# A change to a kernel

A Trainium2 kernel in raw Bass. Each change is traced through the code before it is run; then its result is given, and at the end why.

## The inputs

From the reference program:

~~~python
D_MODEL = 1024
BATCH = 1
SEQ = 512
DEPTH = 1
CHUNK = 64
N_PREV_CHUNKS = 8
HEAD_DIM = 64
N_HEADS_A = 8
REL_CLIP = 128
N_HEADS_B = 8
N_KV_B = 2
N_IDX_HEADS = 8
IDX_DIM = 64
TOPK_MAX = 256
Q_BLOCK = 128
ROPE_THETA = 500000.0
ROT_DIM = HEAD_DIM // 4
D_FF = 2816
EPS = 1e-6
WIDTH_A = N_HEADS_A * HEAD_DIM
WIDTH_B = N_HEADS_B * HEAD_DIM
WIDTH_KV_B = N_KV_B * HEAD_DIM
SPLIT_SIZES = (WIDTH_A, WIDTH_A, WIDTH_A,
               WIDTH_B, WIDTH_KV_B, WIDTH_KV_B,
               N_IDX_HEADS * IDX_DIM, IDX_DIM,
               N_IDX_HEADS,
               D_MODEL, D_MODEL)
D_IN = sum(SPLIT_SIZES)
N_MIXERS = 2
SB_HEADS = 16
SB_HEAD_DIM = D_MODEL // SB_HEADS
LRU_WIDTH = D_MODEL
LRU_BLOCKS = 16
LRU_BLOCK_W = LRU_WIDTH // LRU_BLOCKS
LRU_C = 8.0
CONV_W = 4
NORM_EPS = 1e-6
_drawn_inputs = setup_inputs
def setup_inputs(seed=0):
    out = dict(first_inputs(seed))
    for name, value in second_inputs(seed + 1).items():
        if name != "x":
            out[name + "_2"] = value
    return out
def setup_inputs(seed=0):
    import zlib
    import numpy as np
    out = dict(_drawn_inputs(seed))
    spreads = {}
    factors = {'n1_g': 4.362,
     'n2_g': 4.548,
     'rel_bias': 4.402,
     'n3_g': 6.512,
     'l0_ff1_norm_2': 6.249,
     'l0_mix_norm_2': 4.459,
     'l0_sb_q_norm_2': 8.0,
     'l0_sb_k_norm_2': 8.0,
     'l0_ff2_norm_2': 8.0}
    for name, (base, spread) in spreads.items():
        noise = np.random.default_rng([zlib.crc32(name.encode()), seed]).standard_normal(out[name].shape)
        drawn = base * np.exp(spread * noise) if base else spread * noise
        out[name] = __import__('jax').numpy.asarray(drawn.astype(out[name].dtype))
    for name, factor in factors.items():
        out[name] = (out[name] * factor).astype(out[name].dtype)
    return out
~~~

## The kernel

This version passes the check below. Parts that the changes do not touch are left out, as marked.

~~~python
from contextlib import ExitStack
import numpy as np
import concourse.bass as bass
from concourse import mybir
F32, F32R, BF16 = mybir.dt.float32, mybir.dt.float32r, mybir.dt.bfloat16
ACT, ALU = mybir.ActivationFunctionType, mybir.AluOpType
P = 128
TOK = 512
D = 1024
DT = D // P
FT = 2816 // P
QT = TOK // P
HD = 64
HEADS = 8
SB_HEADS = 16
# ... lines 16 to 18 left out
NSLOT = 4
AHEAD = 2
UK = 8
# ... lines 22 to 27 stand in the diff
U_GATE = U_PROJ + PROJ_UNITS
U_OUT = U_GATE + GATE_UNITS
U_FFN2 = U_OUT + OUT_UNITS
# ... lines 31 to 37 stand in the diff
S_START, S_FFN1, S_MIX1, S_FINAL, S_FFN3, S_MIX2 = range(6)
T_START, T_FFN1, T_MIX1, T_FINAL, T_FFN3, T_MIX2 = range(6)
G_FINAL = 6
FFN_STAT = [S_START, S_MIX1, S_FINAL, S_MIX2]
FFN_INPUT = [T_START, T_MIX1, T_FINAL, T_MIX2]
KI, QI, KB, VB, QB, QA, KA, VA = range(8)
PROJ = [(KI, 0)] + [(QI, t) for t in range(4)] + [(what, t) for t in range(4) for what in (QA, KA, VA)] + [
    (KB, 0), (VB, 0), (QB, 0), (QB, 1), (QB, 2), (QB, 3)]
PROJ_ALONE = 8
ROPE = [n for n, (what, _) in enumerate(PROJ) if what in (KI, QI, KB, QB)]
VALUES = [n for n, (what, _) in enumerate(PROJ) if what in (VA, VB)]
# ... lines 49 to 54 stand in the diff
INDEX_AT = [(2, 7), (3, 2), (3, 6), (4, 2), (4, 6), (5, 2), (5, 5), (6, 1), (6, 4), (6, 7), (7, 2), (7, 5)]
ROUNDS = TOPK // 8
TOP_EACH = 2
STEPS = [(0, i, c) for c in range(4) for i in range(QT)] + [(1, i, c) for i in range(QT) for c in range(4)]
# ... lines 59 to 63 left out
def filled(t):
    first = (len(PROJ) - PROJ_ALONE) * UK
# ... lines 66 to 72 left out
def turned_in(m):
    first = [PROJ_ALONE - 1] if m == 0 else []
# ... lines 75 to 83 left out
def build(nc, ctx, weights, consts, consts_b, ropes, rel, gain_cols, head_gains, x, out):
    size = {F32: 4, F32R: 4, BF16: 2}
    fixed = [(nc.sbuf_base + 63) // 64 * 64]
    def place(name, shape, dt=F32, where=fixed):
        tensor = nc.alloc_sbuf_tensor_at(name, shape, dt, offset=where[0])
        where[0] += (int(np.prod(shape[1:])) * size[dt] + 31) // 32 * 32
        assert where[0] <= nc.sbuf_usable_end
        return tensor
    const_b = place("const_b", [P, 2, P], BF16)
    ident_b, far_b = const_b[:, 0, :], const_b[:, 1, :]
    gains = place("gains", [P, 7, DT])
    head_gain = place("head_gain", [P, 4])
    eps_col = place("eps_col", [P, 1])
# ... lines 97 to 102 left out
    X = place("x_sb", [P, DT, TOK])
    xn_hi = place("xn_hi", [P, DT, TOK], F32R)
    xn_lo = place("xn_lo", [P, DT, TOK], F32R)
    raw = [place(f"raw{s}", [P, UK, P]) for s in range(NSLOT)]
    w_hi = [place(f"w_hi{s}", [P, UK, P], F32R) for s in range(NSLOT)]
    w_lo = [place(f"w_lo{s}", [P, UK, P], F32R) for s in range(NSLOT)]
    rstd = place("rstd", [P, TOK])
# ... lines 110 to 117 stand in the diff
    h_lo = place("h_lo", [P, FT, TOK], F32R, at)
# ... lines 119 to 125 stand in the diff
    va = place("va", [P, 2, QT, P], F32, at)
    bias = place("bias", [P, HEADS, TOK], F32, at)
# ... lines 128 to 132 left out
    at = [region + 25 * TOK * 4]
# ... lines 134 to 143 left out
    at = [region]
    gates = place("gates", [P, 2 * DT, TOK], F32, at)
    at = [region + 12 * TOK * 4]
    m_hi = place("m_hi", [P, DT, TOK], F32R, at)
# ... lines 148 to 165 stand in the diff
    qk_sq += [[place(f"k_sq_{part}", [P, TOK], F32R, at) for part in ("hi", "lo")]]
    PS = ctx.enter_context(nc.psum_tensor("ps", [P, 8, TOK], F32))
    ps_flat = PS[:, :, :].rearrange("p b n -> p (b n)")
    names = """hi_done lo_done unit_done consts_in to_round_in gains_in head_gains_in rope_in bias_in cols_ready
# ... lines 170 to 172 left out
        tables_scaled plain_made rope_sined rope_cosed rope_turned rope_added
        wi_made ki_twice wt_turned wt_copied v_made v_turned v_copied
# ... lines 175 to 183 stand in the diff
    def evacuated_1(n):
        what, t = PROJ[n]
        if n in ROPE:
            return S["rope_cosed"], ROPE.index(n) + 1
# ... lines 188 to 193 left out
        return S["gate_in"], n + PROJ_ALONE - len(PROJ) + 1
# ... lines 195 to 201 stand in the diff
    def _(sp):
        def load(u, s):
            sp.dma_start(raw[s][:, :, :], weights[u]).then_inc(raw_landed[s], 16)
        def load_next(turn, s):
            sp.wait_ge(S["lo_done"], NSLOT * turn + (s + 1 - NSLOT))
            load(NSLOT * turn + s, s)
        load(0, 0)
        sp.dma_start(gains[:, :, :], gain_cols).then_inc(S["gains_in"], 16)
        for k in range(DT):
            sp.dma_start(X[:, k, :], x[:, k, :]).then_inc(x_landed[k], 16)
            if k == 5:
# ... lines 213 to 219 stand in the diff
        with sp.Fori(1, U_PROJ // NSLOT) as it:
            for s in range(NSLOT):
                load_next(it, s)
        for n, (what, t) in enumerate(PROJ):
            sp.wait_ge(S["lo_done"], U_PROJ + n + 1 - NSLOT)
            s = (U_PROJ + n) % NSLOT
            sp.dma_start(raw[s][:, :, :], weights[U_PROJ + STORED[what] + t]).then_inc(raw_landed[s], 16)
# ... lines 227 to 237 stand in the diff
        sp.wait_ge(S["stored"], 16 * DT)
    @block.gpsimd
    def _(pool):
        def rest(turn, s):
            pool.wait_ge(S["hi_done"], NSLOT * turn + (s + 1))
            nc.gpsimd.tensor_tensor(w_lo[s][:, :, :], raw[s][:, :, :], w_hi[s][:, :, :].bitcast(F32),
                                    ALU.subtract).then_inc(S["lo_done"], 1)
# ... lines 245 to 250 left out
    def _(pe):
        def unit(u, s, outs, tiles, before=None, start=True, stop=True, part=None):
            k0, k1 = part or (0, len(tiles))
            if k0 == 0:
                pe.wait_ge(S["lo_done"], u + 1)
            for k in range(k0, k1):
                hi, lo = tiles[k]
                if before:
                    before(k)
                opens = start and (k == 0 or outs[k] != outs[k - 1])
                ends = stop and (k == len(tiles) - 1 or outs[k] != outs[k + 1])
                to = PS[:, outs[k], :]
                pe.matmul(to, w_hi[s][:, k, :], hi, start=opens, stop=False)
                pe.matmul(to, w_hi[s][:, k, :], lo, start=False, stop=False)
                last = pe.matmul(to, w_lo[s][:, k, :], hi, start=False, stop=ends)
            if k1 == len(tiles):
                last.then_inc(S["unit_done"], 1)
        xn = [(xn_hi[:, k, :], xn_lo[:, k, :]) for k in range(DT)]
        def mean_square(stat):
            pe.wait_ge(S["ssq_done"], DT * (stat + 1))
            pe.matmul(PS[:, mean_bank(stat), :], mean_all, ssq[:, :], start=True, stop=True)\
              .then_inc(S["ms_done"], 1)
        def first_unit_waits(t, stat):
            def before(k):
                if k == DT - 1 and stat != S_START:
                    mean_square(stat)
                    if stat == S_FINAL:
                        pe.wait_ge(S["ssq2_done"], DT)
                        pe.matmul(PS[:, 5, :], mean_all, scratch[:, 0, :], start=True, stop=True)\
                          .then_inc(S["ms2_done"], 1)
# ... lines 281 to 287 stand in the diff
                for g in range(2):
                    if n and isinstance(F, int):
                        bank_left(FFN_RES[n], 2 * j + g)
                    unit(u + g, (FFN_BASE[n] + 2 * j + g) % NSLOT, [2 * j + g] * UK, xn, before if g == 0 else None)
# ... lines 292 to 297 left out
            with pe.Fori(1, FT // 2) as it:
                for j in range(2):
                    pe.wait_ge(S["h_made"], 2 * it + (FT * n + j - 1))
                    tile(2 * it + j, j)
        def residual(u0, kinds, tiles, ready, freed, freed0):
            def body(it):
                for j in range(4):
                    pe.wait_ge(freed, 4 * it + (freed0 + j - 3))
# ... lines 306 to 313 left out
        def ffn_down(n):
            def ready(k):
# ... lines 316 to 334 left out
        def projection_1():
            for n in range(PROJ_ALONE):
# ... lines 337 to 341 left out
                for k in range(UK):
                    unit(u, u % NSLOT, [n % 4] * UK, xn, first_unit_waits(T_FFN1, S_FFN1) if n == 0 else None,
                         part=(k, k + 1))
# ... lines 345 to 382 left out
        def turn_weights(n):
            br, i, c = STEPS[n]
            for a in range(2):
# ... lines 386 to 388 left out
                for j in range(i + 1):
                    last = pe.transpose(PS[:, 6 + a, P * j:P * (j + 1)],
                                        scratch[:, 2 * (n % 2) + a, P * j:P * (j + 1)], ident)
                last.then_inc(S["p_turned"], 1)
        def weigh_values(n):
# ... lines 394 to 400 left out
            for j in range(i + 1):
                for a in range(2):
                    h = HEADS_OF[br][c][a]
                    cols, to = slice(HD * a, HD * a + HD), slice(HD * (h % 2), HD * (h % 2) + HD)
                    at = P * (e if br == 0 else h // 2)
                    v = va[:, c % 2, j, cols] if br == 0 else vb[:, j, cols]
                    last = pe.matmul(PS[to, group % 2, at:at + P], v, p_t[:, a, P * j:P * (j + 1)],
# ... lines 408 to 437 left out
        def mixer_out_1():
            pe.wait_ge(S["gate_in"], 2 * DT)
            pe.wait_ge(S["merged"], DT - 1)
            residual(U_OUT, [(0, DT)], [(m_hi[:, k, :], m_lo[:, k, :]) for k in range(DT)],
                     lambda k: pe.wait_ge(S["m_lo_done"], k + 1), S["x_updated"], DT * MIX_RES[0])
        def project(k0, k1):
            for g in range(k0, k1):
# ... lines 445 to 468 stand in the diff
            pe.matmul(out, a[0], b[1], start=False, stop=False, skip_group_check=True)
            return pe.matmul(out, a[1], b[0], start=False, stop=True, skip_group_check=True)
# ... lines 471 to 567 stand in the diff
        attention_1()
# ... lines 569 to 578 left out
    def _(act):
        def copy(dst, src):
            return nc.scalar.activation(dst, src, ACT.Copy)
        def round_weights(u, s, turn):
            act.wait_ge(raw_landed[s], 16 * turn + 16)
            if not (isinstance(u, int) and u < NSLOT):
                act.wait_ge(S["unit_done"], u + (1 - NSLOT))
            copy(w_hi[s][:, :, :], raw[s][:, :, :]).then_inc(S["hi_done"], 1)
        def ahead(u):
            if u + AHEAD < UNITS:
                round_weights(u + AHEAD, (u + AHEAD) % NSLOT, (u + AHEAD) // NSLOT)
# ... lines 590 to 683 left out
        def attention_1():
            for m in range(LAST_STEP + 1):
# ... lines 686 to 690 left out
                if m < len(STEPS):
                    W = P * (STEPS[m][1] + 1)
# ... lines 693 to 698 left out
                if 1 <= m <= len(STEPS):
                    W = P * (STEPS[m - 1][1] + 1)
                    if m >= 2:
                        act.wait_ge(S["pv_done"], m - 1)
                    for a in range(2):
                        act.wait_ge(S["p_turned"], 2 * m - 1 + a)
                        copy(p_t[:, a, 0:W], PS[:, 6 + a, 0:W]).then_inc(S["pt_copied"], 1)
                for n in turned_in(m):
                    copy_values(n)
        def merge():
# ... lines 709 to 713 left out
            for n in range(DT):
                ahead(U_GATE + 2 * DT + n)
                if n + 1 < DT:
                    sigmoids(n + 1)
# ... lines 718 to 724 stand in the diff
                  .then_inc(S["qk_sq_done"], 1)
                if t:
                    act.wait_ge(S["qk_ms"], 2 * t + c - 1)
                act.wait_ge(S["qk_sq_done"], 2 * t + c + 1)
# ... lines 729 to 749 stand in the diff
            act.preload_act_table_set("natural_log_exp_and_others")
            head_square(0, 0)
            head_square(0, 1)
# ... lines 753 to 765 stand in the diff
                act.wait_ge(S["e_done"], h + 1)
# ... lines 767 to 790 stand in the diff
            act.wait_ge(x_landed[k], 16)
# ... lines 792 to 814 left out
    def _(dve):
# ... lines 816 to 892 left out
        def update(k, bank, units, factor, r, t, stat, b):
            dve.wait_ge(S["unit_done"], units)
            nc.vector.scalar_tensor_tensor(X[:, k, :], PS[:, bank, :], factor, X[:, k, :],
                                           ALU.mult, ALU.add).then_inc(S["x_updated"], 1)
            if stat is not None:
                dve.wait_ge(S["x_updated"], k + (DT * r + 1))
                tail(k, b, t, stat)
        def evacuate(dst, bank, factor):
            if factor == 1.0:
                return multiply(dst, PS[:, bank, :], rstd[:, :])
            return scale_two(dst, PS[:, bank, :], factor, rstd[:, :])
# ... lines 904 to 959 left out
        def add_index(p):
            t, i = INDEX[p]
            W = P * (i + 1)
# ... lines 963 to 999 left out
        def add_bias(m):
            br, i, c = STEPS[m]
            W = P * (i + 1)
# ... lines 1003 to 1006 left out
            for a in range(2):
                add = bias[:, 2 * c + a, W - 1::-1] if br == 0 else mask[i][:, :]
# ... lines 1009 to 1014 left out
        def normalise(m):
            W = P * (STEPS[m][1] + 1)
# ... lines 1017 to 1025 left out
        def split_group(g):
            dve.wait_ge(S["o_hi_done"], g + 1)
            if g < QT:
                dst, hi, src = o_lo[0][:, g, :], o_hi[0][:, g, :], PS[:, g % 2, :]
            else:
                dst, hi = (part[1][:, :, P * (g - QT):P * (g - QT + 1)] for part in (o_lo, o_hi))
# ... lines 1032 to 1055 left out
        def merge():
            for n in range(DT):
                b = 4 * (n % 2)
                dve.wait_ge(S["unit_done"], U_GATE + 2 * DT + n + 1)
# ... lines 1060 to 1063 left out
                nc.vector.tensor_tensor(scratch[:, 5 + n % 2, :], scratch[:, 3, :], scratch[:, 4, :], ALU.add)\
                    .then_inc(S["merged"], 1)
                dve.wait_ge(S["m_hi_done"], n + 1)
# ... lines 1067 to 1082 stand in the diff
                                        ALU.subtract).then_inc(S["qk_sq_split"], 1)
            def head_norm(t, c):
                dve.wait_ge(S["qk_inv"], 2 * t + c + 1)
                hi, lo = (part[:, t % 2, :] for part in (sb_q, sb_k)[c])
                full = scratch[:, c, :]
                scale_two(full, full, head_gain[:, 2 + c:3 + c], scratch[:, 4 + c, :])\
                    .then_inc(S["qk_normed"], 1)
                dve.wait_ge(S["qk_normed"], 2 * t + c + 1)
# ... lines 1091 to 1166 stand in the diff
        dve.wait_ge(S["gains_in"], 16)
        for k in range(DT):
            split_input(k, T_START)
# ... lines 1170 to 1176 stand in the diff
        nc.vector.tensor_copy(head_gain[:, 3:4], head_gain[:, 1:2]).then_inc(S["cols_ready"], 1)
        ffn_up(0)
        residual(FFN_BASE[0] + UP_UNITS, len(DOWN), 0.5, FFN_RES[0], T_FFN1, S_FFN1)
# ... lines 1180 to 1184 left out
        residual(FFN_BASE[1] + UP_UNITS, len(DOWN), 0.5, FFN_RES[1], T_FINAL, S_FINAL)
        ffn_up(2)
        residual(FFN_BASE[2] + UP_UNITS, len(DOWN), 0.5, FFN_RES[2], T_FFN3, S_FFN3)
        mixer_2()
# ... lines 1189 to 1203 stand in the diff
    k, n = w.shape
# ... lines 1205 to 1210 left out
def _mixer_units(w_in, w_a, w_b, w_out):
    width = HEADS * HD
# ... lines 1213 to 1217 left out
    both = np.concatenate([_units(w_a), _units(w_b)], axis=2)
    gate = np.stack([_units(np.ascontiguousarray(ga)), _units(np.ascontiguousarray(gb))], axis=1)
    return proj + [gate.reshape(2 * DT, P, UK, P), both, _units(w_out)]
def _constants():
# ... lines 1222 to 1228 left out
    consts = np.stack([rows == cols, np.full((P, P), 1.0 / D), swap, head / HD, -1.0 * upto,
# ... lines 1230 to 1238 left out
def kernel(**inputs):
# ... lines 1240 to 1254 left out
    consts, consts_b, ropes = _constants()
# ... lines 1256 to 1274 left out
~~~

## The check

Each version is built for the chip and then run in the instruction-level simulator with its race detector on. The run must end, and the outputs must be finite and agree with the reference within bounds. A version can fail by a data race, a semaphore race, a deadlock, NaN or inf, wrong values, a read of memory that it has not written, or a refusal by the build. The simulator fills memory that was never written with NaN and refuses most reads of bytes that still belong to an earlier tile. The race detector takes semaphore waits and drains, with what follows from them, as order. Queue order serves between TensorE's matmuls and transposes, except in the row-tile case below; on another engine it does not order a compute instruction's write after an earlier compute instruction's read, whatever the distance. It also counts as data races, when nothing orders them, two engines on one PSUM bank and 32-partition quadrant, reads included; two matmuls from different row tiles of one tiling mode into one bank and quadrant; and two Pool instructions in which different Q7 cores both read or both write the same 16 partitions, the cores being counted from each operand's start partition. A wait on an engine's compute instruction covers its earlier compute instructions. Most reads of SBUF or PSUM bytes last written under another tensor's name are refused, padding included.

## Change 1, to the kernel above

~~~diff
--- before.py
+++ after.py
@@ -22,6 +22,7 @@
 DOWN = [(0, 8), (8, 16), (16, FT)]
 UP_UNITS, DOWN_UNITS = 2 * FT, len(DOWN) * DT
 PROJ_UNITS, GATE_UNITS, QKV_UNITS, OUT_UNITS = 23, 3 * DT, 3 * DT, DT
+PAIRS = SB_HEADS // 2
 FFN_UNITS = UP_UNITS + DOWN_UNITS
 U_FFN1 = 0
 U_PROJ = U_FFN1 + FFN_UNITS
@@ -31,7 +32,7 @@
 U_FFN3 = U_FFN2 + FFN_UNITS
 U_QKV = U_FFN3 + FFN_UNITS
 U_SBO = U_QKV + QKV_UNITS
-U_FFN4 = U_SBO + OUT_UNITS
+U_FFN4 = U_SBO + OUT_UNITS + 1
 UNITS = U_FFN4 + FFN_UNITS
 FFN_BASE = [U_FFN1, U_FFN2, U_FFN3, U_FFN4]
 FFN_RES, MIX_RES = [0, 2, 3, 5], [1, 4]
@@ -49,6 +50,20 @@
 QUERY = (QI, QB, QA)
 STORED = {KI: 0, QI: 1, QA: 5, KA: 9, VA: 13, KB: 17, VB: 18, QB: 19}
 AGAIN = (U_GATE + NSLOT - 1) // NSLOT * NSLOT
+STREAM = [(0, 0), (1, 0)]
+for _t in range(PAIRS - 1):
+    STREAM += [(0, _t + 1), (1, _t + 1), (2, _t)]
+STREAM += [(2, PAIRS - 1)]
+LEAD = 3 * UK + 6
+OUT_AT = [24, 25, 26, 27, 28, 30, 31, 32]
+OUT_BANK = [6, 7, 6, 7, 3, 0, 5, 2]
+OUT_FIRST = [6, 6, 6, 7]
+AT_AGAIN = 29
+PIECES = [[(0, 6), (1, 7)], [(2, 6), (3, 7)], [(4, 6), (5, 7)], [(7, 7)]]
+AGAIN_BANK = [6, 7, 4, 1]
+LAST_BANK = AGAIN_BANK + OUT_BANK[4:]
+BESIDE = [[3 * (h // 2) + (7 if h % 2 else 5)] for h in range(SB_HEADS - 2)] + [[27], [30]]
+BEHIND = [[] if h % 2 else [3 * (h // 2) + 6] for h in range(SB_HEADS - 3)] + [[26], [28, 29], [31]]
 QUARTER = HD // 8
 PARTNER = [*range(QUARTER, 2 * QUARTER), *range(QUARTER), *range(2 * QUARTER, 32)]
 INDEX = [(t, i) for t in range(4) for i in range(1, QT)]
@@ -110,8 +125,7 @@
     ssq = place("ssq", [P, TOK])
     const = place("const", [P, 2, P])
     ident, mean_all = (const[:, n, :] for n in range(2))
-    const_r = place("const_r", [P, 3, P], F32R)
-    mean_head_r, minus_upto_r, minus_ones_r = (const_r[:, n, :] for n in range(3))
+    mean_head_r = place("const_r", [P, P], F32R)
     region = (fixed[0] + 511) // 512 * 512
     at = [region]
     h_hi = place("h_hi", [P, FT, TOK], F32R, at)
@@ -119,7 +133,7 @@
     scratch = place("scratch", [P, 7, TOK], F32, at)
     at = [region]
     first_squares = place("first_squares", [P, DT, TOK], F32, at)
-    to_round = place("to_round", [P, 3, P], F32, at)
+    to_round = place("to_round", [P, P], F32, at)
     at = [region]
     qa = place("qa", [P, 2, TOK], F32, at)
     ka = place("ka", [P, 2, TOK], F32, at)
@@ -148,18 +162,22 @@
     m_lo = place("m_lo", [P, DT, TOK], F32R, at)
     def gate(j):
         return gates[:, (j + 12) % 16, :]
-    width = [TOK - P * j for j in range(QT)]
-    col = [0, width[0], width[0] + width[1] + width[3], width[0] + width[1]]
-    SBW = sum(width)
+    wide = [P * (i + 1) for i in range(QT)]
+    col = [wide[3] + wide[2], wide[3] + wide[2] + wide[0], wide[3], 0]
+    long = [TOK - P * j for j in range(QT)]
+    row = [0, long[0], long[0] + long[1] + long[3], long[0] + long[1]]
+    turned = 3 * TOK
+    SBW = sum(wide)
     at = [region]
     sb_q = [place(f"sb_q_{part}", [P, 2, TOK], F32R, at) for part in ("hi", "lo")]
     sb_k = [place(f"sb_k_{part}", [P, 2, TOK], F32R, at) for part in ("hi", "lo")]
-    sb_v = place("sb_v", [P, 2, 2, QT, P], F32R, at)
+    sb_v = place("sb_v", [P, QT, P], F32, at)
     so_hi = place("so_hi", [P, DT, TOK], F32R, at)
     so_lo = place("so_lo", [P, DT, TOK], F32R, at)
     sb_e = place("sb_e", [P, SBW], F32, at)
-    sp = [place(f"sp_{part}", [P, SBW], F32R, at) for part in ("hi", "lo")]
-    sb_w = [place(f"sb_w_{part}", [P, SBW], F32R, at) for part in ("hi", "lo")]
+    sb_s = place("sb_s", [P, SBW], F32, at)
+    sb_w = [place(f"sb_w_{a}", [P, SBW], F32, at) for a in range(2)]
+    goes_on = place("goes_on", [P, SBW], F32, at)
     qk_sq = [[place(f"q_sq_{part}", [P, TOK], F32R, at) for part in ("hi", "lo")]]
     assert at[0] <= region + 2 * FT * TOK * 4
     at = [region + 2 * FT * TOK * 4 + 2 * TOK * 4]
@@ -175,9 +193,9 @@
         idx_done relu_done idx_added score_ready top_found top_taken mask_ready bias_ready
         s_done s_biased p_made inv_made p_normed p_turned pt_copied pv_done o_hi_done
         o_lo_done gate_in gate_sig branch_gated merged m_hi_done m_lo_done
-        qk_made qk_sq_done qk_sq_hi qk_sq_split qk_ms qk_ln qk_inv qk_normed qk_hi qk_split sv_made sv_turned sv_hi sv_split so_main
-        z_done abs_done e_done l_done sp_done sp_hi_done sp_split cum_done
-        w_done w_hi_done w_split sb_pv so_hi_done so_lo_done stored""".split()
+        qk_made qk_sq_done qk_sq_hi qk_sq_split qk_ms qk_ln qk_inv qk_normed qk_hi qk_split sv_made sv_turned sv_copied goes_on_made
+        z_done abs_done e_done l_done sp_done sums_done lw_done
+        w_done w_turned w_copied sb_pv so_hi_done so_lo_done x_part again_done stored""".split()
     S = {name: ctx.enter_context(nc.semaphore(name)) for name in names}
     raw_landed = [ctx.enter_context(nc.semaphore(f"raw_landed{s}")) for s in range(NSLOT)]
     x_landed = [ctx.enter_context(nc.semaphore(f"x_landed{k}")) for k in range(DT)]
@@ -195,7 +213,7 @@
     def unit_between(n):
         return U_PROJ + PROJ_ALONE + n
     def evacuated_2(n):
-        t, c = divmod(n, 3)
+        c, t = STREAM[n]
         return (S["sv_made"], t + 1) if c == 2 else (S["qk_made"], 2 * t + c + 1)
     block = ctx.enter_context(nc.Block())
     @block.sync
@@ -213,7 +231,7 @@
                 load(1, 1)
         load(2, 2)
         sp.dma_start(const[:, :, :], consts[:, 0:2]).then_inc(S["consts_in"], 16)
-        sp.dma_start(to_round[:, :, :], consts[:, 3:6]).then_inc(S["to_round_in"], 16)
+        sp.dma_start(to_round[:, :], consts[:, 3]).then_inc(S["to_round_in"], 16)
         sp.dma_start(const_b[:, :, :], consts_b).then_inc(S["consts_in"], 16)
         load(3, 3)
         sp.dma_start(head_gain[:, 0:2], head_gains).then_inc(S["head_gains_in"], 16)
@@ -227,11 +245,27 @@
         for u in range(U_GATE, AGAIN):
             sp.wait_ge(S["lo_done"], u + 1 - NSLOT)
             load(u, u % NSLOT)
-        with sp.Fori(AGAIN // NSLOT, UNITS // NSLOT) as it:
+        with sp.Fori(AGAIN // NSLOT, U_QKV // NSLOT) as it:
             for s in range(NSLOT):
                 load_next(it, s)
-        for s in range(UNITS % NSLOT):
-            load_next(UNITS // NSLOT, s)
+        for u in range(U_QKV // NSLOT * NSLOT, U_FFN4):
+            sp.wait_ge(S["lo_done"], u + 1 - NSLOT)
+            n, s = u - U_QKV, u % NSLOT
+            if n < 0:
+                load(u, s)
+            elif n < QKV_UNITS:
+                c, t = STREAM[n]
+                sp.dma_start(raw[s][:, :, :], weights[U_QKV + 3 * t + c]).then_inc(raw_landed[s], 16)
+            elif n == AT_AGAIN:
+                sp.dma_start(raw[s][:, :, :].rearrange("p (u k) c -> p u k c", u=4),
+                             weights[U_SBO:U_SBO + 4, :, 6:8, :].rearrange("u p k c -> p u k c"))\
+                    .then_inc(raw_landed[s], 16)
+            else:
+                sp.dma_start(raw[s][:, :, :], weights[U_SBO + OUT_AT.index(n)]).then_inc(raw_landed[s], 16)
+        with sp.Fori(U_FFN4 // NSLOT, UNITS // NSLOT) as it:
+            for s in range(NSLOT):
+                sp.wait_ge(S["lo_done"], NSLOT * it + (s + 1 - NSLOT))
+                load(NSLOT * it + (s - 1), s)
         for n in range(DT):
             sp.wait_ge(S["x_updated"], DT * FFN_RES[3] + n + 1)
             sp.dma_start(out[:, n, :], X[:, n, :]).then_inc(S["stored"], 16)
@@ -281,7 +315,8 @@
                 pe.wait_ge(S["xn_lo_done"], DT * t + k + 1)
             return before
         def bank_left(residuals, bank):
-            pe.wait_ge(S["x_updated"], DT * (residuals - 1) + DT - 3 + bank)
+            at = LAST_BANK.index(bank) if residuals == FFN_RES[3] else DT - 4 + bank
+            pe.wait_ge(S["x_updated"], DT * (residuals - 1) + at + 1)
         def ffn_up(n):
             def tile(F, j, before=None):
                 u = FFN_BASE[n] + 2 * F
@@ -445,24 +480,22 @@
                 n, k = divmod(g, UK)
                 if k == 0 and n >= 2:
                     pe.wait_ge(*evacuated_2(n - 2))
-                unit(U_QKV + n, (U_QKV + n) % NSLOT, [4 + n % 2] * UK, xn,
+                unit(U_QKV + n, (U_QKV + n) % NSLOT, [6 + n % 2] * UK, xn,
                      first_unit_waits(T_FFN3, S_FFN3) if n == 0 else None, part=(k, k + 1))
         def head_mean_square(t, c):
             pe.wait_ge(S["qk_sq_split"], 2 * t + c + 1)
             if t == 0 and c == 0:
-                pe.wait_ge(S["rms_done"], S_FFN3 + 1)
-            if t and c == 0:
-                pe.wait_ge(S["sv_split"], 2 * t)
-            if t and c == 1:
-                pe.wait_ge(S["qk_ln"], 2 * t)
-            pe.matmul(PS[:, 6 + c, :], mean_head_r, qk_sq[c][0][:, :], start=True, stop=False)
-            pe.matmul(PS[:, 6 + c, :], mean_head_r, qk_sq[c][1][:, :], start=False, stop=True)\
+                pe.wait_ge(S["x_updated"], DT * (FFN_RES[2] + 1))
+            if t >= 2 and c == 0:
+                pe.wait_ge(S["w_copied"], 2 * t - 2)
+            pe.matmul(PS[:, 3 + c, :], mean_head_r[:, :], qk_sq[c][0][:, :], start=True, stop=False)
+            pe.matmul(PS[:, 3 + c, :], mean_head_r[:, :], qk_sq[c][1][:, :], start=False, stop=True)\
               .then_inc(S["qk_ms"], 1)
         def turn_values(t):
             pe.wait_ge(S["sv_made"], t + 1)
-            pe.wait_ge(S["qk_ln"], 2 * t + 1)
+            pe.wait_ge(S["w_copied"], 2 * t + 1)
             for i in range(QT):
-                last = pe.transpose(PS[:, 6, P * i:P * (i + 1)], scratch[:, 6, P * i:P * (i + 1)], ident)
+                last = pe.transpose(PS[:, 4, P * i:P * (i + 1)], scratch[:, 6, P * i:P * (i + 1)], ident)
             last.then_inc(S["sv_turned"], 1)
         def three(out, a, b, start):
             pe.matmul(out, a[0], b[0], start=start, stop=False, skip_group_check=True)
@@ -471,97 +504,129 @@
         def stick_scores(h):
             r, b = HD * (h % 2), h // 2 % 2
             pe.wait_ge(S["qk_split"], 2 * (h // 2) + 2)
-            if h == 0:
-                pe.wait_ge(S["x_updated"], DT * (FFN_RES[2] + 1))
+            if h:
+                pe.wait_ge(S["lw_done"], h)
+            for i in (3, 2, 0, 1):
+                three(ps_flat[:, col[i]:col[i] + wide[i]],
+                      [q[r:r + HD, b, P * i:P * (i + 1)] for q in sb_q],
+                      [k[r:r + HD, b, 0:wide[i]] for k in sb_k], i > 0)
+            for i in (3, 1):
+                at = col[i] + P * i
+                pe.matmul(ps_flat[:, at:at + P], far_b, ident_b, start=False, stop=True, skip_group_check=True)
+            at = col[2] + 2 * P
+            pe.matmul(ps_flat[:, at:at + 2 * P].rearrange("p (b n) -> p b n", n=P), far_b,
+                      ident_b.unsqueeze(1).broadcast_to([P, 2, P]),
+                      start=False, stop=True, skip_group_check=True).then_inc(S["z_done"], 1)
+        def turn_sticks(h, base):
+            t, odd = divmod(h, 2)
+            pe.wait_ge(S["w_done"], h + 1)
+            if h == SB_HEADS - 1:
+                pe.wait_ge(S["lw_done"], h + 1)
+            elif odd:
+                pe.wait_ge(S["sv_copied"], t + 1)
+            elif t + 1 < PAIRS:
+                pe.wait_ge(S["qk_ln"], 2 * t + 4)
+            if not odd and t:
+                pe.wait_ge(S["so_lo_done"], t)
+            if h:
+                pe.wait_ge(S["w_copied"], h)
+            for i in range(QT):
+                for j in range(i + 1):
+                    to = base + row[j] + P * (i - j)
+                    last = pe.transpose(ps_flat[:, to:to + P], sb_s[:, col[i] + P * j:col[i] + P * (j + 1)], ident)
+            last.then_inc(S["w_turned"], 1)
+        def weigh(t):
+            pe.wait_ge(S["w_copied"], 2 * t + 2)
+            pe.wait_ge(S["sv_copied"], t + 1)
+            if t == 0:
+                pe.wait_ge(S["rms_done"], S_FFN3 + 1)
             else:
-                pe.wait_ge(S["w_done"], h)
+                pe.wait_ge(S["so_lo_done"], t)
             for j in range(QT):
-                three(ps_flat[:, col[j]:col[j] + width[j]],
-                      [k[r:r + HD, b, P * j:P * (j + 1)] for k in sb_k],
-                      [q[r:r + HD, b, P * j:TOK] for q in sb_q], j < 3)
-            for j in (0, 2):
-                pe.matmul(ps_flat[:, col[j]:col[j] + P], ident_b, far_b,
-                          start=False, stop=True, skip_group_check=True)
-            apart = col[3] - col[1]
-            two = ps_flat[:, col[1]:col[1] + 2 * apart].rearrange("p (b n) -> p b n", n=apart)[:, :, 0:P]
-            pe.matmul(two, ident_b, far_b.unsqueeze(1).broadcast_to([P, 2, P]),
-                      start=False, stop=True, skip_group_check=True).then_inc(S["z_done"], 1)
-        def cumulate(h):
-            for part, ready in ((sp[0], S["sp_hi_done"]), (sp[1], S["sp_split"])):
-                pe.wait_ge(ready, h + 1)
-                for j in range(QT):
-                    for k in range(j, QT):
-                        to = col[j] + P * (k - j)
-                        last = pe.matmul(ps_flat[:, to:to + width[k]], (minus_upto_r if k == j else minus_ones_r),
-                                         part[:, col[k]:col[k] + width[k]],
-                                         start=False, stop=True, skip_group_check=True)
-            last.then_inc(S["cum_done"], 1)
-        def weigh(h):
-            pe.wait_ge(S["w_split"], h + 1)
-            pe.wait_ge(S["sv_split"], h + 1)
-            if h:
-                pe.wait_ge(S["so_lo_done"], h)
-            for j in range(QT):
-                for part in sb_w:
-                    last = pe.matmul(PS[:, 3, P * j:TOK], sb_v[:, h // 2 % 2, h % 2, j, :],
-                                     part[:, col[j]:col[j] + width[j]], start=(j == 0 and part is sb_w[0]),
-                                     stop=True, skip_group_check=True)
+                for a in range(2):
+                    d = slice(HD * a, HD * a + HD)
+                    last = pe.matmul(PS[d, 5, P * j:TOK], sb_v[:, j, d], sb_w[a][:, row[j]:row[j] + long[j]],
+                                     start=(j == 0), stop=True, skip_group_check=True)
             last.then_inc(S["sb_pv"], 1)
         so = [(so_hi[:, k, :], so_lo[:, k, :]) for k in range(DT)]
         def out_part(n, k0, k1):
-            unit(U_SBO + n, (U_SBO + n) % NSLOT, [(n + 4) % 8] * DT, so,
-                 lambda k: pe.wait_ge(S["so_lo_done"], 2 * k + 2), part=(k0, k1))
+            whole = OUT_FIRST[n] if n < 4 else DT
+            unit(U_QKV + OUT_AT[n], (U_QKV + OUT_AT[n]) % NSLOT, [OUT_BANK[n]] * whole, so[:whole],
+                 lambda k: pe.wait_ge(S["so_lo_done"], k + 1), part=(k0, k1))
+        def again(n, e):
+            u = U_QKV + AT_AGAIN
+            if n == e == 0:
+                pe.wait_ge(S["lo_done"], u + 1)
+            i, k = PIECES[n][e]
+            pe.wait_ge(S["so_lo_done"], k + 1)
+            to, (hi, lo) = PS[:, AGAIN_BANK[n], :], so[k]
+            ends = e == len(PIECES[n]) - 1
+            pe.matmul(to, w_hi[u % NSLOT][:, i, :], hi, start=(e == 0), stop=False)
+            pe.matmul(to, w_hi[u % NSLOT][:, i, :], lo, start=False, stop=False)
+            last = pe.matmul(to, w_lo[u % NSLOT][:, i, :], hi, start=False, stop=ends)
+            if n == 3:
+                last.then_inc(S["unit_done"], 1)
+            elif ends:
+                last.then_inc(S["again_done"], 1)
         def mixer_2():
-            pairs = SB_HEADS // 2
             project(0, 2 * UK + 3)
             head_mean_square(0, 0)
             project(2 * UK + 3, 2 * UK + 5)
             head_mean_square(0, 1)
-            project(2 * UK + 5, 3 * UK + 6)
+            project(2 * UK + 5, LEAD)
             for h in range(SB_HEADS):
                 t, odd = divmod(h, 2)
-                at = 3 * (t + 1) * UK
-                more = t + 1 < pairs
+                at = LEAD + 3 * UK * t
                 stick_scores(h)
-                if not odd:
-                    if more:
-                        project(at + 6, at + 8)
+                if h:
+                    turn_sticks(h - 1, turned)
+                if not odd and t + 1 < PAIRS:
+                    project(at, at + 4)
+                    head_mean_square(t + 1, 0)
+                    if t:
+                        weigh(t - 1)
+                    head_mean_square(t + 1, 1)
+                    project(at + 4, at + 10)
+                elif not odd:
+                    pe.wait_ge(S["sv_made"], PAIRS)
+                    out_part(1, 0, 4)
+                    weigh(t - 1)
+                    out_part(1, 4, 6)
+                    pe.wait_ge(S["x_part"], 1)
+                    out_part(2, 0, 6)
+                elif t + 2 < PAIRS:
+                    project(at + 10, at + 14)
                     turn_values(t)
-                    if more:
-                        project(at + 8, at + 16)
-                    else:
-                        pe.wait_ge(*evacuated_2(3 * pairs - 1))
-                        out_part(1, 0, pairs - 2)
-                        out_part(3, 0, 4)
-                elif t + 2 < pairs:
-                    project(at + 18, at + 28)
-                elif more:
-                    project(at + 18, at + 24)
-                    out_part(0, 0, 4)
+                    project(at + 14, at + 24)
+                elif t + 1 < PAIRS:
+                    project(at + 10, at + 14)
+                    turn_values(t)
+                    project(at + 14, at + 18)
+                    pe.wait_ge(S["sv_made"], PAIRS - 1)
+                    out_part(0, 0, 6)
                 else:
-                    pe.wait_ge(S["sv_split"], 2 * pairs)
-                    out_part(2, 0, pairs - 2)
-                    out_part(0, pairs - 2, pairs - 1)
-                if h:
-                    weigh(h - 1)
-                cumulate(h)
-                if not odd and more:
-                    head_mean_square(t + 1, 0)
-                    project(at + 16, at + 18)
-                    head_mean_square(t + 1, 1)
-                elif not odd:
-                    out_part(3, 4, pairs - 2)
-                elif t + 2 < pairs:
-                    project(at + 28, at + 30)
-                elif more:
-                    out_part(0, 4, pairs - 2)
-            for n in range(1, 4):
-                out_part(n, pairs - 2, pairs - 1)
-            weigh(SB_HEADS - 1)
-            for n in range(4):
-                out_part(n, pairs - 1, pairs)
-            for n in range(4, DT):
-                out_part(n, 0, DT)
+                    pe.wait_ge(S["x_part"], 2)
+                    out_part(3, 0, 4)
+                    turn_values(t)
+                    out_part(3, 4, 7)
+                    out_part(4, 0, 7)
+            pe.wait_ge(S["x_part"], 3)
+            again(0, 0)
+            pe.wait_ge(S["x_part"], 4)
+            again(1, 0)
+            turn_sticks(SB_HEADS - 1, 0)
+            pe.wait_ge(S["sv_copied"], PAIRS)
+            again(2, 0)
+            weigh(PAIRS - 1)
+            out_part(5, 0, 3)
+            out_part(4, 7, 8)
+            again(0, 1)
+            again(1, 1)
+            again(2, 1)
+            again(3, 0)
+            out_part(5, 3, DT)
+            out_part(6, 0, DT)
+            out_part(7, 0, DT)
         ffn_up(0)
         ffn_down(0)
         projection_1()
@@ -718,7 +783,6 @@
                 act.wait_ge(S["merged"], n + 1)
                 copy(m_hi[:, n, :], scratch[:, 5 + n % 2, :]).then_inc(S["m_hi_done"], 1)
         def mixer_2():
-            pairs = SB_HEADS // 2
             def head_square(t, c):
                 act.wait_ge(S["qk_made"], 2 * t + c + 1)
                 nc.scalar.activation(scratch[:, 4 + c, :], scratch[:, c, :], ACT.Square)\
@@ -729,21 +793,22 @@
                 copy(qk_sq[c][0][:, :], scratch[:, 4 + c, :]).then_inc(S["qk_sq_hi"], 1)
             def head_rms(t, c):
                 act.wait_ge(S["qk_ms"], 2 * t + c + 1)
-                nc.scalar.activation(scratch[:, 4 + c, :], PS[:, 6 + c, :], ACT.Ln, bias=eps_col[:, 0:1])\
+                nc.scalar.activation(scratch[:, 4 + c, :], PS[:, 3 + c, :], ACT.Ln, bias=eps_col[:, 0:1])\
                   .then_inc(S["qk_ln"], 1)
                 act.wait_ge(S["qk_ln"], 2 * t + c + 1)
                 nc.scalar.activation(scratch[:, 4 + c, :], scratch[:, 4 + c, :], ACT.Exp, scale=-0.5)\
                   .then_inc(S["qk_inv"], 1)
-            def round_values(t):
+            def copy_sticks_values(t):
                 act.wait_ge(S["sv_turned"], t + 1)
-                for a in range(2):
-                    d = slice(HD * a, HD * a + HD)
-                    copy(sb_v[:, t % 2, a, :, d], PS[:, 6, :].rearrange("p (i n) -> p i n", i=QT)[:, :, d])\
-                        .then_inc(S["sv_hi"], 1)
-            def round_out(h):
-                r = HD * (h % 2)
-                act.wait_ge(S["sb_pv"], h + 1)
-                copy(so_hi[r:r + HD, h // 2, :], PS[r:r + HD, 3, :]).then_inc(S["so_hi_done"], 1)
+                if t:
+                    act.wait_ge(S["sb_pv"], t)
+                copy(sb_v[:, :, :], PS[:, 4, :].rearrange("p (i n) -> p i n", i=QT)).then_inc(S["sv_copied"], 1)
+            def round_out(t):
+                act.wait_ge(S["sb_pv"], t + 1)
+                copy(so_hi[:, t, :], PS[:, 5, :]).then_inc(S["so_hi_done"], 1)
+            def round_unit(n):
+                u = U_QKV + n
+                round_weights(u, u % NSLOT, u // NSLOT)
             ahead(U_QKV)
             root_mean_square(S_FFN3)
             ahead(U_QKV + 1)
@@ -753,13 +818,13 @@
             ahead(U_QKV + 2)
             head_rms(0, 0)
             head_rms(0, 1)
-            ahead(U_QKV + 3)
+            head_square(1, 0)
             for h in range(SB_HEADS):
                 t, odd = divmod(h, 2)
-                more = t + 1 < pairs
+                more = t + 1 < PAIRS
                 act.wait_ge(S["z_done"], h + 1)
                 if h:
-                    act.wait_ge(S["w_split"], h)
+                    act.wait_ge(S["sums_done"], h)
                 nc.scalar.activation(sb_e[:, :], ps_flat[:, 0:SBW], ACT.Abs).then_inc(S["abs_done"], 1)
                 act.wait_ge(S["abs_done"], h + 1)
                 nc.scalar.activation(sb_e[:, :], sb_e[:, :], ACT.Exp, scale=-1.0).then_inc(S["e_done"], 1)
@@ -767,24 +832,30 @@
                 nc.scalar.activation(sb_e[:, :], sb_e[:, :], ACT.Ln, bias=one_col[:, 0:1]).then_inc(S["l_done"], 1)
                 if not odd:
                     if more:
-                        head_square(t + 1, 0)
-                    round_values(t)
-                elif more:
-                    head_rms(t + 1, 1)
-                if h:
-                    round_out(h - 1)
-                if not odd and more:
-                    head_square(t + 1, 1)
-                act.wait_ge(S["cum_done"], h + 1)
-                nc.scalar.activation(sb_e[:, :], ps_flat[:, 0:SBW], ACT.Exp).then_inc(S["w_done"], 1)
-                if not odd and more:
-                    head_rms(t + 1, 0)
-                for n in rounded_behind(h):
-                    ahead(U_QKV + n - AHEAD)
-            round_out(SB_HEADS - 1)
+                        head_square(t + 1, 1)
+                        head_rms(t + 1, 0)
+                    if t:
+                        round_out(t - 1)
+                    if more:
+                        head_rms(t + 1, 1)
+                else:
+                    copy_sticks_values(t)
+                act.wait_ge(S["sums_done"], h + 1)
+                for n in BESIDE[h]:
+                    round_unit(n)
+                act.wait_ge(S["lw_done"], h + 1)
+                nc.scalar.activation(sb_s[:, :], sb_s[:, :], ACT.Exp).then_inc(S["w_done"], 1)
+                if odd and t + 2 < PAIRS:
+                    head_square(t + 2, 0)
+                for n in BEHIND[h]:
+                    round_unit(n)
+            round_out(PAIRS - 1)
+            round_unit(OUT_AT[7])
             for k in range(DT):
-                if k + 2 < DT:
-                    ahead(U_SBO + k + 2)
+                if k == 2:
+                    ahead(U_FFN4 - AHEAD)
+                if k == 5:
+                    ahead(U_FFN4 + 1 - AHEAD)
                 tail(k, k % 2, MIX_RES[1], T_MIX2, S_MIX2)
         round_weights(0, 0, 0)
         for k in range(DT):
@@ -1067,16 +1138,15 @@
                 nc.vector.tensor_tensor(m_lo[:, n, :], scratch[:, 5 + n % 2, :], m_hi[:, n, :].bitcast(F32),
                                         ALU.subtract).then_inc(S["m_lo_done"], 1)
         def mixer_2():
-            pairs = SB_HEADS // 2
             def make(t, c):
-                n = 3 * t + c
+                n = STREAM.index((c, t))
                 dve.wait_ge(S["unit_done"], U_QKV + n + 1)
                 if c == 2:
                     if t:
                         dve.wait_ge(S["sv_turned"], t)
-                    evacuate(scratch[:, 6, :], 4 + n % 2, 1.0).then_inc(S["sv_made"], 1)
+                    evacuate(scratch[:, 6, :], 6 + n % 2, 1.0).then_inc(S["sv_made"], 1)
                 else:
-                    evacuate(scratch[:, c, :], 4 + n % 2, 1.0).then_inc(S["qk_made"], 1)
+                    evacuate(scratch[:, c, :], 6 + n % 2, 1.0).then_inc(S["qk_made"], 1)
             def split_squares(t, c):
                 dve.wait_ge(S["qk_sq_hi"], 2 * t + c + 1)
                 nc.vector.tensor_tensor(qk_sq[c][1][:, :], scratch[:, 4 + c, :], qk_sq[c][0][:, :].bitcast(F32),
@@ -1091,76 +1161,93 @@
                 nc.vector.tensor_copy(hi, full).then_inc(S["qk_hi"], 1)
                 dve.wait_ge(S["qk_hi"], 2 * t + c + 1)
                 nc.vector.tensor_tensor(lo, full, hi.bitcast(F32), ALU.subtract).then_inc(S["qk_split"], 1)
-            def split_values(t):
-                dve.wait_ge(S["sv_hi"], 2 * t + 2)
-                for a in range(2):
-                    d, other = slice(HD * a, HD * a + HD), slice(HD - HD * a, P - HD * a)
-                    nc.vector.tensor_tensor(sb_v[:, t % 2, a, :, other],
-                                            PS[:, 6, :].rearrange("p (i n) -> p i n", i=QT)[:, :, d],
-                                            sb_v[:, t % 2, a, :, d].bitcast(F32), ALU.subtract)\
-                        .then_inc(S["sv_split"], 1)
-            def split_out(h):
-                r = HD * (h % 2)
-                dve.wait_ge(S["so_hi_done"], h + 1)
-                other = HD - r
-                lo = so_lo[r:r + HD, h // 2, :]
-                nc.vector.tensor_tensor(lo, PS[r:r + HD, 3, :], so_hi[r:r + HD, h // 2, :].bitcast(F32),
-                                        ALU.subtract).then_inc(S["so_main"], 1)
-                dve.wait_ge(S["so_main"], h + 1)
-                nc.vector.tensor_tensor(lo, PS[other:other + HD, 3, :], lo.bitcast(F32), ALU.add)\
+            def copy_sticks(h, base):
+                dve.wait_ge(S["w_turned"], h + 1)
+                if h >= 2:
+                    dve.wait_ge(S["sb_pv"], h // 2)
+                nc.vector.tensor_copy(sb_w[h % 2][:, :], ps_flat[:, base:base + SBW]).then_inc(S["w_copied"], 1)
+            def sums_from_the_end(h):
+                if h:
+                    dve.wait_ge(S["w_turned"], h)
+                dve.wait_ge(S["sp_done"], h + 1)
+                nc.vector.tensor_tensor_scan(sb_s[:, ::-1], goes_on[:, ::-1], sb_e[:, ::-1], 0.0, ALU.mult, ALU.add)\
+                    .then_inc(S["sums_done"], 1)
+                dve.wait_ge(S["sums_done"], h + 1)
+                nc.vector.tensor_tensor(sb_s[:, :], ps_flat[:, 0:SBW], sb_s[:, :], ALU.subtract)\
+                    .then_inc(S["lw_done"], 1)
+            def split_out(t):
+                dve.wait_ge(S["so_hi_done"], t + 1)
+                nc.vector.tensor_tensor(so_lo[:, t, :], PS[:, 5, :], so_hi[:, t, :].bitcast(F32), ALU.subtract)\
                     .then_inc(S["so_lo_done"], 1)
+            def add_first_part(n):
+                dve.wait_ge(S["unit_done"], U_QKV + OUT_AT[n] + 1)
+                nc.vector.tensor_tensor(X[:, n, :], PS[:, OUT_BANK[n], :], X[:, n, :], ALU.add)\
+                    .then_inc(S["x_part"], 1)
+            def update_from(k):
+                if k < 3:
+                    dve.wait_ge(S["again_done"], k + 1)
+                if k < 4:
+                    dve.wait_ge(S["x_part"], k + 1)
+                return U_QKV + (AT_AGAIN if k == 3 else OUT_AT[4] if k < 3 else OUT_AT[k]) + 1
             reciprocal_rms(S_FFN3)
             dve.wait_ge(S["cols_ready"], 3)
             make(0, 0)
+            nc.vector.memset(goes_on[:, :], 1.0).then_inc(S["goes_on_made"], 1)
+            dve.wait_ge(S["goes_on_made"], 1)
+            for n, i in enumerate((3, 2, 0)):
+                nc.vector.memset(goes_on[:, col[i] + wide[i] - 1:col[i] + wide[i]], 0.0)\
+                    .then_inc(S["goes_on_made"], 1)
             make(0, 1)
             split_squares(0, 0)
             split_squares(0, 1)
             head_norm(0, 0)
             head_norm(0, 1)
-            make(0, 2)
+            make(1, 0)
             zero_ssq(S_MIX2)
+            dve.wait_ge(S["goes_on_made"], 4)
             for h in range(SB_HEADS):
                 t, odd = divmod(h, 2)
-                more = t + 1 < pairs
+                more = t + 1 < PAIRS
                 if not odd and more:
-                    make(t + 1, 0)
+                    split_squares(t + 1, 0)
+                if h:
+                    copy_sticks(h - 1, turned)
+                if odd and more:
+                    make(t, 2)
+                elif odd:
+                    add_first_part(2)
+                elif more:
+                    make(t + 1, 1)
+                else:
+                    add_first_part(0)
                 dve.wait_ge(S["l_done"], h + 1)
                 nc.vector.scalar_tensor_tensor(sb_e[:, :], ps_flat[:, 0:SBW], 0.0, sb_e[:, :], ALU.max, ALU.add)\
                     .then_inc(S["sp_done"], 1)
-                dve.wait_ge(S["sp_done"], h + 1)
-                if h:
-                    dve.wait_ge(S["cum_done"], h)
-                nc.vector.tensor_copy(sp[0][:, :], sb_e[:, :]).then_inc(S["sp_hi_done"], 1)
-                dve.wait_ge(S["sp_hi_done"], h + 1)
-                nc.vector.tensor_tensor(sp[1][:, :], sb_e[:, :], sp[0][:, :].bitcast(F32), ALU.subtract)\
-                    .then_inc(S["sp_split"], 1)
+                if not odd and more:
+                    split_squares(t + 1, 1)
+                sums_from_the_end(h)
                 if not odd:
-                    split_values(t)
+                    if t:
+                        split_out(t - 1)
                     if more:
-                        split_squares(t + 1, 0)
-                        make(t + 1, 1)
-                        split_squares(t + 1, 1)
+                        head_norm(t + 1, 0)
+                        head_norm(t + 1, 1)
+                    else:
+                        add_first_part(1)
+                elif t + 2 < PAIRS:
+                    make(t + 2, 0)
                 elif more:
-                    head_norm(t + 1, 0)
-                    head_norm(t + 1, 1)
-                dve.wait_ge(S["w_done"], h + 1)
-                if h:
-                    dve.wait_ge(S["sb_pv"], h)
-                nc.vector.tensor_copy(sb_w[0][:, :], sb_e[:, :]).then_inc(S["w_hi_done"], 1)
-                dve.wait_ge(S["w_hi_done"], h + 1)
-                nc.vector.tensor_tensor(sb_w[1][:, :], sb_e[:, :], sb_w[0][:, :].bitcast(F32), ALU.subtract)\
-                    .then_inc(S["w_split"], 1)
-                if odd and more:
                     make(t + 1, 2)
-                if h:
-                    split_out(h - 1)
-            split_out(SB_HEADS - 1)
+                else:
+                    add_first_part(3)
+            copy_sticks(SB_HEADS - 1, 0)
+            split_out(PAIRS - 1)
             for k in range(4):
-                update(k, (k + 4) % 8, U_SBO + k + 1, 1.0, MIX_RES[1], T_MIX2, None, k % 2)
+                update(k, LAST_BANK[k], update_from(k), 1.0, MIX_RES[1], T_MIX2, None, k % 2)
             for k in range(4):
                 tail(k, k % 2, T_MIX2, S_MIX2)
             for k in range(4, DT):
-                update(k, (k + 4) % 8, U_SBO + k + 1, 1.0, MIX_RES[1], T_MIX2, S_MIX2, k % 2)
+                update(k, LAST_BANK[k], update_from(k), 1.0, MIX_RES[1], T_MIX2, S_MIX2, k % 2)
         nc.vector.memset(eps_col[:, :], EPS).then_inc(S["cols_ready"], 1)
         nc.vector.memset(one_col[:, :], 1.0).then_inc(S["cols_ready"], 1)
         zero_ssq(S_START)
@@ -1170,7 +1257,7 @@
         for k in range(DT):
             add_square(k, first_squares[:, k, :], S_START)
         dve.wait_ge(S["to_round_in"], 16)
-        nc.vector.tensor_copy(const_r[:, :, :], to_round[:, :, :])
+        nc.vector.tensor_copy(mean_head_r[:, :], to_round[:, :])
         dve.wait_ge(S["head_gains_in"], 16)
         nc.vector.tensor_scalar(head_gain[:, 2:3], head_gain[:, 0:1], HD ** -0.5, None, ALU.mult)
         multiply(gains[:, T_FINAL, :], gains[:, T_FINAL, :], gains[:, G_FINAL, :])
@@ -1189,15 +1276,7 @@
         ffn_up(3)
         residual(FFN_BASE[3] + UP_UNITS, len(DOWN), 0.5, FFN_RES[3], None, None)
 def mean_bank(stat):
-    return 7 if stat == S_FFN3 else 4
-def rounded_behind(h):
-    t, odd = divmod(h, 2)
-    first = 3 * (t + 2)
-    if h >= SB_HEADS - 2:
-        return range(0)
-    if h == SB_HEADS - 3:
-        return range(first + 2, first + 4)
-    return range(first + 2, first + 3) if odd else range(first, first + 2)
+    return 5 if stat == S_FFN3 else 4
 def index_in(n):
     return [p for p, (unit, _) in enumerate(INDEX_AT) if unit == n]
 def _units(w, width=P):
~~~

### Trace

1. Hunks in order.
- `PAIRS`; `U_FFN4` moves up one unit; tables `STREAM`, `OUT_AT`, `BESIDE`, `BEHIND`, `PIECES`, `LAST_BANK`.
- `const_r`/`to_round` shrink to one matrix.
- `col`, `row`, `turned`; new `sb_v`, `sb_s`, `sb_w`, `goes_on`.
- Semaphores swapped; `evacuated_2` follows `STREAM`.
- SP loads in stream order, plus a gathered unit 29.
- PE: projections in banks 6/7, head mean squares in 3/4, scores [query, key] in 0-2, transposes in 3-5, outputs in 5, split output units.
- ACT and DVE: matching copies, a reversed scan replacing the cumulating matmuls, first-part additions into X; `mean_bank(S_FFN3)` is 5.

2. Unit numbers. FFN_UNITS = 68, so U_PROJ 68, U_GATE 91, U_OUT 115, U_FFN2 123, U_FFN3 191, U_QKV 259, U_SBO 283, U_FFN4 292, UNITS 360. SP loops 92..255, then 256..291, then iterations 73..89 for 292..359. Both ends divide by 4, so dropping the remainder loop loses nothing. FFN4 reads `weights[u - 1]`, starting at 291 = U_SBO + 8, which is right. Unit n < 24 reads `U_QKV + 3 * t + c`, the stored order.

3. Gathered unit 29: index i = 2u + (k-6). `PIECES[0]` (0,6),(1,7), `[1]` 2,3, `[2]` 4,5 and `[3]` (7,7) agree. `OUT_FIRST` covers k 0-5 three times and 0-6 once, so every k is summed once. The SBUF side keeps partitions in dim 0 and is contiguous.

4. ACT rounding order. The prelude rounds 2,3,4; h=0 gives 5,6; h=1 gives 7; h=2 gives 8,9; h=12 gives 23,24; h=13 gives 25,26; h=14 gives 27,28,29; h=15 gives 30,31; then 32, then 292 and 293 from `ahead`. It is consecutive. PE finishes out0..out4 (24-28), `again(3, 0)` (29), then 30-32, so `unit_done` counts in unit order as well.

5. Space: q/k 16384, sb_v 2048, so 32768, five 5120-byte buffers 25600, q_sq 4096: 80896 against 90112. It fits.

6. Scores. col[3]=0, col[2]=512, col[0]=896, col[1]=1024. Start flags: i=3, 2 and 1 start banks 0, 1 and 2; i=0 has start false after i=2 cleared bank 1. By the Trainium skill's PSUM page, clear bits overwrite, and columns 384-511 are disjoint from i=2's. The mask is now `far_b` stationary, giving its transpose, as query rows need. The pair at 768..1023 is contiguous: the diagonal of i=2 and all of i=0.

7. Scan. Reversed, it begins at column 1279, the end of i=1, with initial 0. Zeros in `goes_on` lie at 511, 895 and 1023, the ends of blocks 3, 2 and 0. Each block therefore restarts and gives the inclusive sum from the key onward, as the old upto matrix did. Masked entries contribute max(z,0)+ln(1+0)=0. Four increments match `wait_ge(S["goes_on_made"], 4)`.

8. Transposes. Key block j, query i lands at base+row[j]+P*(i-j); `weigh` reads row[j] for long[j] columns into P*j:TOK. Base 1536 gives banks 3, 4 and half of 5. The two `a` halves write separate quadrants, so each may start at j=0.

9. Banks 3/4, middle trip t=3. At h=6 PE turns sticks 5 after `sv_copied >= 3`; `head_mean_square(4, 0)` waits `w_copied >= 6`, so copy 5 is finished. At h=7 sticks 6 wait `qk_ln >= 10`, covering both means of pair 4. `turn_values(3)` waits `w_copied >= 7`; sticks 7 wait `sv_copied >= 4`. At h=0 the means of pair 1 follow `stick_scores(0)`'s wait on `qk_split`, after both earlier Ln reads.

10. Bank 5. Does the next transpose overwrite outputs being split? `turn_sticks` for even h waits `so_lo_done >= t`, and split_out follows round_out through `so_hi_done`. The initial mean in bank 5 is read by ACT before any `w_done`, so sticks 0 is ordered behind it.

11. First use of banks 6/7 and 3. Could `project` at n=0 hit an unread FFN3 residual? `bank_left` before FFN units gives k=4+bank for banks 0-3, and the residual waits allow four outstanding output tiles, so those banks are 0-3. The line choosing them is left out. Bank 3 is covered by `x_updated >= DT * 4`.

12. Buffers. Scan h waits `w_turned >= h` before overwriting sb_s; Abs waits `sums_done >= h` before overwriting sb_e. `copy_sticks(h)` waits `sb_pv >= h // 2`, freeing sb_w. sb_v is rewritten after `sb_pv >= t`. `make(1, 0)` rewrites scratch 0 after head_norm(0,1)'s wait on `qk_hi` 2, which covers the earlier subtraction; `make(1, 1)` comes behind the wait on `qk_sq_hi` 3, incremented after DVE's `qk_made` 3. head_norm at h=2t reuses the q/k half last read by scores 2t-1, behind `l_done` and hence `z_done`.

13. Deadlock, first trip. PE runs units 0-2 and six parts of 3; make(1,0) needs unit 2, present. At h=0 four more parts finish unit 3 for make(1,1); ACT squares, DVE splits after `sp_done`, PE forms the means, ACT takes the roots. PE then finishes unit 4, rounded in the prelude. At h=1 make(0,2) uses it; PE goes through unit 5 and part of 6, both rounded during h=0.

14. Tail. At h=13 unit 23 completes; out0 enters bank 6 after `sv_made >= 7`, the evacuation of unit 22. At h=14 out1 waits `sv_made` 8, out2 waits `x_part` 1; at h=15 out3 waits `x_part` 2. DVE adds parts 0,1 during h=14 and 2,3 during h=15, none needing a later PE part. out4 takes bank 3 after `w_copied` 15. Sticks 15 go to banks 0-2 after `lw_done` 16; bank 4 is free by `sv_copied` 8; out5 in bank 0 and again(3) in bank 1 follow `w_copied` 16. out6 in bank 5 has only `so_lo_done` 1 at its own k=0, which looks weak; `again(0, 1)` already waited for 8.

15. Rounding unit 32 needs unit 28; out4's last part needs `so_lo_done` 8, whose round_out precedes that rounding. Unit 292 needs unit 29, reachable while ACT runs tails 0 and 1. No cycle appears.

16. Final updates wait `again_done`, `x_part` and the unit counts; `update_from(3)` uses unit 29. Banks [6,7,4,1,3,0,5,2] match PE. ffn_up(3) waits updates 5,3,7,4 for banks 0-3. The mean in bank 4 follows all the squares.

17. Constants: `consts[:, 3]` is the head matrix. fp32 value matmuls resemble those printed for attention 1.

18. No fault was found. The riskiest access is the transpose into banks 3-5 shared with means, values and outputs; the waits on `qk_ln`, `sv_copied`, `so_lo_done` and `w_copied` in `turn_sticks` close it. The unseen residual bank line and the build's view of the gathered DMA and reversed scan remain small risks. The forecast is a pass.

Verdict before the run: it passes the check (chance of passing: 85 in 100).

### Result

The version passed the check. It also gave the right result on a Trainium2 chip.

## Why change 1 passed

A near version failed with a data race:

~~~text
PsumBankConflict: PSUM bank conflict (core 0): Activation READ(ps) and the earlier PE WRITE(ps) both use PSUM bank 2, partitions 0-31, and nothing orders them: the earlier instruction is PE instruction #6677 and engine Activation is only synchronized with PE instructions through #6668.
Prior Instruction I-4389 :  PE Matmult out=[dt.float32@ps_set+1408:[[4096, 128], [1, 128]]] in=[dt.float32@const_72_set:[[256, 128], [1, 128]], dt.float32@sb_s_110_set+256:[[1280, 128], [1, 128]]] start_tensor_calc=True stop_tensor_calc=True is_transpose=True tile_size=(128, 128) tile_position=(0, 0) 
[cut]
~~~

From that version to this one (the hunks that bear on the fault; 4 others are left out):

~~~diff
--- before.py
+++ after.py
@@ -166,5 +166,6 @@
     col = [wide[3] + wide[2], wide[3] + wide[2] + wide[0], wide[3], 0]
     long = [TOK - P * j for j in range(QT)]
-    row = [long[2], long[2] + long[0], 0, long[2] + long[0] + long[1]]
+    row = [0, long[0], long[0] + long[1] + long[3], long[0] + long[1]]
+    turned = 3 * TOK
     SBW = sum(wide)
     at = [region]
@@ -526,4 +527,6 @@
             elif t + 1 < PAIRS:
                 pe.wait_ge(S["qk_ln"], 2 * t + 4)
+            if not odd and t:
+                pe.wait_ge(S["so_lo_done"], t)
             if h:
                 pe.wait_ge(S["w_copied"], h)
@@ -543,5 +546,5 @@
                 for a in range(2):
                     d = slice(HD * a, HD * a + HD)
-                    last = pe.matmul(PS[d, 7, P * j:TOK], sb_v[:, j, d], sb_w[a][:, row[j]:row[j] + long[j]],
+                    last = pe.matmul(PS[d, 5, P * j:TOK], sb_v[:, j, d], sb_w[a][:, row[j]:row[j] + long[j]],
                                      start=(j == 0), stop=True, skip_group_check=True)
             last.then_inc(S["sb_pv"], 1)
@@ -577,5 +580,5 @@
                 stick_scores(h)
                 if h:
-                    turn_sticks(h - 1, SBW)
+                    turn_sticks(h - 1, turned)
                 if not odd and t + 1 < PAIRS:
                     project(at, at + 4)
@@ -803,5 +806,5 @@
             def round_out(t):
                 act.wait_ge(S["sb_pv"], t + 1)
-                copy(so_hi[:, t, :], PS[:, 7, :]).then_inc(S["so_hi_done"], 1)
+                copy(so_hi[:, t, :], PS[:, 5, :]).then_inc(S["so_hi_done"], 1)
             def round_unit(n):
                 u = U_QKV + n
@@ -1175,5 +1178,5 @@
             def split_out(t):
                 dve.wait_ge(S["so_hi_done"], t + 1)
-                nc.vector.tensor_tensor(so_lo[:, t, :], PS[:, 7, :], so_hi[:, t, :].bitcast(F32), ALU.subtract)\
+                nc.vector.tensor_tensor(so_lo[:, t, :], PS[:, 5, :], so_hi[:, t, :].bitcast(F32), ALU.subtract)\
                     .then_inc(S["so_lo_done"], 1)
             def add_first_part(n):
@@ -1209,5 +1212,5 @@
                     split_squares(t + 1, 0)
                 if h:
-                    copy_sticks(h - 1, SBW)
+                    copy_sticks(h - 1, turned)
                 if odd and more:
                     make(t, 2)
~~~

The easiest place to break is the overlap in which PE turns head h-1's sticks while ACT still reads head h's scores. `stick_scores(h)` fills columns 0 to 1279, so it ends halfway through bank 2. `z_done` then releases ACT's Abs over `ps_flat[:, 0:SBW]`, and PE goes straight on to `turn_sticks(h - 1, turned)`, which nothing orders against that read.

What keeps it right is `turned = 3 * TOK`: 1536 is the first column of bank 3, so the turned sticks use banks 3, 4 and half of 5.

The near version passed `SBW`, 1280, which lies inside bank 2. Its message names a transpose to `ps_set+1408` from `sb_s` +256. That is j=2, i=3: 1280 + row[2] (0) + 128. It is bank 2, while ACT read the same bank, likely in the Abs. The columns differ, but the rule goes by bank and 32-partition quadrant. The message and the Trainium skill's PSUM page both say so, and that page gives `PSUM_COLLISION` on hardware. The near version on a chip: not run.

The new `row` lets no block cross a bank from base 1536. Bank 5 now also holds the outputs, so `pe.wait_ge(S["so_lo_done"], t)` in `turn_sticks` protects their split, and `w_copied` in `weigh` guards the other direction. The final call uses base 0, but only after `lw_done` 16.

The trace in hindsight. The forecast was right. Step 8 decided it by placing base 1536 in "banks 3, 4 and half of 5", with step 10 closing bank 5. The trace never names the near fault, head h's scores being read during the transposes of h-1, and step 18 credits only the waits, not the bank-aligned base.

Step 13 is false: "At h=0 four more parts finish unit 3". `project(at, at + 4)` is parts 30 to 33: two finish unit 3 and two begin unit 4. Its no-deadlock conclusion stands.

Step 11 rested on a left-out line for the residual banks, and step 17 on resemblance to attention 1. The passing run settles both for the simulator, along with the build's view of the gathered DMA and the reversed scan. The separate chip run gave the right result.

To carry over. When PE work for one head is moved beside another engine's reads of the next head's PSUM, turn each flat column base into a bank number: a base placed just behind a range that ends mid-bank shares that bank, and disjoint columns do not help. When the moved region then shares a bank with other results, look for waits in both directions.
